# A change to a kernel

A Trainium2 kernel in Tile. Each change is traced through the code before it is run; then its result is given, and at the end why.

## The inputs

From the reference program:

~~~python
D_MODEL = 1024
BATCH = 1
SEQ = 1024
DEPTH = 2
N_A_LAYERS = DEPTH // 2
N_B_LAYERS = DEPTH - N_A_LAYERS
M_EXPAND = 2
M_D_INNER = M_EXPAND * D_MODEL
M_HEADDIM = 64
M_HEADS = M_D_INNER // M_HEADDIM
M_GROUPS = 4
M_D_STATE = 128
M_D_CONV = 4
M_CHUNK = 128
M_CONV_DIM = M_D_INNER + 2 * M_GROUPS * M_D_STATE
M_IN_DIM = 2 * M_D_INNER + 2 * M_GROUPS * M_D_STATE + M_HEADS
SB_HEAD_DIM = 64
SB_HEADS = D_MODEL // SB_HEAD_DIM
SB_WIDTH = SB_HEADS * SB_HEAD_DIM
SB_BLOCK = 128
EPS = 1e-6
kernel_name = 'yoco_mamba2_stickbreaking_adaln'
_drawn_inputs = setup_inputs
def setup_inputs(seed: int = 0) -> dict:
    key = jax.random.key(seed)
    ks = jax.random.split(key, 24)
    f32 = jnp.float32
    def nrm(k, shape, fan_in, mult=1.0):
        return jax.random.normal(k, shape, f32) * (mult * fan_in ** -0.5)
    def gain(k, shape):
        return 1.0 + 0.05 * jax.random.normal(k, shape, f32)
    def small(k, shape):
        return 0.01 * jax.random.normal(k, shape, f32)
    x = jax.random.normal(ks[0], (BATCH, SEQ, D_MODEL), f32)
    c = jax.random.normal(ks[1], (BATCH, D_MODEL), f32)
    ada_w = nrm(ks[2], (DEPTH, D_MODEL, 3 * D_MODEL), D_MODEL, 0.5)
    ada_b = small(ks[3], (DEPTH, 3 * D_MODEL))
    norm_g = gain(ks[4], (DEPTH, D_MODEL))
    m_in_w = nrm(ks[5], (N_A_LAYERS, D_MODEL, M_IN_DIM), D_MODEL)
    m_conv_w = nrm(ks[6], (N_A_LAYERS, M_D_CONV, M_CONV_DIM), M_D_CONV)
    m_conv_b = small(ks[7], (N_A_LAYERS, M_CONV_DIM))
    dt0 = jnp.exp(jax.random.uniform(ks[8], (N_A_LAYERS, M_HEADS), f32,
                                     np.log(1e-3).astype(np.float32), np.log(1e-1).astype(np.float32)))
    m_dt_bias = dt0 + jnp.log(-jnp.expm1(-dt0))
    m_a_log = jnp.log(jax.random.uniform(ks[9], (N_A_LAYERS, M_HEADS), f32, 1.0, 16.0))
    m_d = 1.0 + 0.1 * jax.random.normal(ks[10], (N_A_LAYERS, M_HEADS), f32)
    m_norm_g = gain(ks[11], (N_A_LAYERS, M_D_INNER))
    m_out_w = nrm(ks[12], (N_A_LAYERS, M_D_INNER, D_MODEL), M_D_INNER)
    kv_ada_w = nrm(ks[13], (D_MODEL, 2 * D_MODEL), D_MODEL, 0.5)
    kv_ada_b = small(ks[14], (2 * D_MODEL,))
    kv_norm_g = gain(ks[15], (D_MODEL,))
    kv_w = nrm(ks[16], (D_MODEL, 2 * SB_WIDTH), D_MODEL)
    sb_in_w = nrm(ks[17], (N_B_LAYERS, D_MODEL, 2 * SB_WIDTH), D_MODEL)
    sb_out_w = nrm(ks[18], (N_B_LAYERS, SB_WIDTH, D_MODEL), SB_WIDTH)
    final_g = gain(ks[19], (D_MODEL,))
    return {'x': x, 'c': c, 'ada_w': ada_w, 'ada_b': ada_b, 'norm_g': norm_g,
            'm_in_w': m_in_w, 'm_conv_w': m_conv_w, 'm_conv_b': m_conv_b,
            'm_dt_bias': m_dt_bias, 'm_a_log': m_a_log, 'm_d': m_d,
            'm_norm_g': m_norm_g, 'm_out_w': m_out_w,
            'kv_ada_w': kv_ada_w, 'kv_ada_b': kv_ada_b, 'kv_norm_g': kv_norm_g, 'kv_w': kv_w,
            'sb_in_w': sb_in_w, 'sb_out_w': sb_out_w, 'final_g': final_g}
def setup_inputs(seed=0):
    import zlib
    import numpy as np
    out = dict(_drawn_inputs(seed))
    spreads = {}
    factors = {'ada_b': 4.536,
     'm_conv_b': 8.0,
     'm_d': 2.99,
     'm_norm_g': 3.998,
     'kv_ada_b': 8.0,
     'kv_norm_g': 7.829}
    for name, (base, spread) in spreads.items():
        noise = np.random.default_rng([zlib.crc32(name.encode()), seed]).standard_normal(out[name].shape)
        drawn = base * np.exp(spread * noise) if base else spread * noise
        out[name] = __import__('jax').numpy.asarray(drawn.astype(out[name].dtype))
    for name, factor in factors.items():
        out[name] = (out[name] * factor).astype(out[name].dtype)
    return out
~~~

## The kernel

This version passes the check below. Parts that the changes do not touch are left out, as marked.

~~~python
from contextlib import ExitStack
import numpy as np
import concourse.bacc as _bacc
import concourse.bass as bass
import concourse.tile as _tile
from concourse import mybir
from concourse._compat import with_exitstack
from concourse.bass_utils import run_bass_kernel_spmd as _run
from concourse.masks import make_identity
F32 = mybir.dt.float32
F32R = mybir.dt.float32r
AF = mybir.ActivationFunctionType
ALU = mybir.AluOpType
PSUM = bass.MemoryType.PSUM
DRAM = bass.MemoryType.DRAM
P = 128
D = 1024
T = 1024
ND = D // P
NH = 2
HT = T // NH
DI = 2048
G = 4
HPG = 8
NC_ = T // P
CPH = HT // P
EPS = 1e-6
LAG = 3
AVD = 1
NPRE = 5
VEC = {}
_o = 0
for _n, _w in (("c", 8), ("b_sh0", 8), ("b_sc0", 8), ("b_ga0", 8), ("b_kvsh", 8), ("b_kvsc", 8),
               ("b_sh1", 8), ("b_sc1", 8), ("b_ga1", 8), ("g0", 8), ("g1", 8), ("gkv", 8),
               ("gfin", 8), ("gm", 16), ("cw", 96), ("cb", 24), ("dsk", 16), ("dtb", 32),
               ("alog", 32)):
    VEC[_n] = (_o, _w)
    _o += _w
NV = _o
def f(ap):
    return ap.bitcast(F32)
@with_exitstack
def tile_trunk(ctx, tc, xT, vec, ada0, adar, wxbc, wwave, wdt, wz, wmo, wk, wv, wq, wqz, wso, out,
               dbg=None):
    nc = tc.nc
    V, S, Q, E, Y = nc.vector, nc.scalar, nc.gpsimd, nc.tensor, nc.sync
    def pool(es, name, bufs=1, **kw):
        return es.enter_context(tc.tile_pool(name=name, bufs=bufs, reuse_waits="tile", **kw))
    const = pool(ctx, "const")
    ident = const.tile([P, P], F32, name="ident")
    make_identity(nc, ident)
    ones = const.tile([P, P], F32, name="ones")
    Q.memset(ones, 1.0)
    tri = const.tile([P, P], F32, name="tri")
    Q.affine_select(out=tri, in_=ones, pattern=[[1, P]], compare_op=ALU.is_ge, fill=0.0, base=0,
                    channel_multiplier=-1)
    epsb = const.tile([P, 1], F32, name="epsb")
    Q.memset(epsb, EPS)
    vt = const.tile([P, NV], F32, name="vt")
    Y.dma_start(out=vt, in_=vec)
    def vv(n, i=None, m=1):
        o, w = VEC[n]
        if i is None:
            return vt[:, o:o + w]
        return vt[:, o + i:o + i + m]
    xs_d = [tc.dram_tile([6, P, T], F32, name=f"xs_d{g}") for g in range(G)]
    ac_d = tc.dram_tile([NC_ * 32, P], F32, name="ac_d")
    ea_d = tc.dram_tile([NC_ * 32, P], F32, name="ea_d")
    ys_d = [[tc.dram_tile([4, P, HT], F32, name=f"ys_d{g}_{hf}") for hf in range(NH)] for g in range(G)]
    x1_d = [[tc.dram_tile([P, HT], F32, name=f"x1_d{d}_{hf}") for hf in range(NH)] for d in range(ND)]
    kd_d = [[tc.dram_tile([P, T], F32, name=f"kd_d{p}_{a}") for a in range(2)] for p in range(8)]
    kl_d = [tc.dram_tile([P, T], F32, name=f"kl_d{p}") for p in range(8)]
    vs_d = [tc.dram_tile([4, P, 8, 256], F32, name=f"vs_d{c}") for c in range(2)]
    gs_d = [[tc.dram_tile([P, HT], F32, name=f"gs_d{p}_{hf}") for hf in range(NH)] for p in range(8)]
    mod = const.tile([P, 8, 8], F32, name="mod")
    SH0, SC0, GA0, KSH, KSC, SH1, SC1, GA1 = range(8)
    cact = const.tile([P, 8], F32, name="cact")
    V.tensor_scalar(out=vv("b_sc0"), in0=vv("b_sc0"), scalar1=1.0, scalar2=None, op0=ALU.add)
    S.activation(cact, vv("c"), AF.Silu)
    tc.keep_in_program_order(S.preload_act_table_set("natural_log_exp_and_others"))
    act = pool(ctx, "act", bufs=32)
    pmm = pool(ctx, "pmm", bufs=2, space=PSUM)
    wp = {}
    def weight_pools(es, n, nr, nw):
        wp["r"] = pool(es, f"wraw{n}", bufs=nr)
        wp["h"] = pool(es, f"whp{n}", bufs=nw)
        wp["l"] = pool(es, f"wlp{n}", bufs=nw)
    esw = ctx.enter_context(ExitStack())
    weight_pools(esw, 0, 2, 2)
    esy = esw.enter_context(ExitStack())
    pdt = pool(esy, "pdtv")
    dtv, wdv, acv, eev, nac = [pdt.tile([P, NC_, 32], F32, name=n)
                               for n in ("dtv", "wdv", "acv", "eev", "nac")]
    def xi(m):
        return (m // 4, m % 4) if m < 16 else (m % 4, 4 + (m - 16) // 4)
    def act_tile(name):
        return act.tile([P, HT], F32R, tag="a", name=name)
    def mm_tile(name):
        return pmm.tile([P, HT], F32, tag="mm", name=name)
    def load_w(src, name, shape=(8, P), parts=1):
        r = wp["r"].tile([P, *shape], F32, tag="r", name="r" + name)
        Y.dma_start(out=r, in_=src)
        h = wp["h"].tile([P, *shape], F32R, tag="h", name="h" + name)
        l = wp["l"].tile([P, *shape], F32R, tag="l", name="l" + name)
        n = shape[0] // parts
        for i in range(0, shape[0], n):
            S.copy(h[:, i:i + n, :], r[:, i:i + n, :])
            V.tensor_tensor(out=l[:, i:i + n, :], in0=r[:, i:i + n, :], in1=f(h[:, i:i + n, :]),
                            op=ALU.subtract)
        return h, l
    def mm3(ps, wh, wl, xh, xl, first, last):
        E.matmul(ps, wh, xh, start=first, stop=False)
        E.matmul(ps, wh, xl, start=False, stop=False)
        E.matmul(ps, wl, xh, start=False, stop=last)
    def mm3r(ps, xh, xl, wh, wl, first, last):
        E.matmul(ps, xh, wh, start=first, stop=False)
        E.matmul(ps, xh, wl, start=False, stop=False)
        E.matmul(ps, xl, wh, start=False, stop=last)
    def inv_rms(ps, r, t, n):
        S.activation(r, ps, AF.Ln, bias=epsb, scale=1.0 / n)
        S.activation(r, r, AF.Exp, scale=-0.5)
        refine(ps, r, t, n)
    def refine(ps, r, t, n):
        V.scalar_tensor_tensor(out=t, in0=r, scalar=-0.5 / n, in1=r, op0=ALU.mult, op1=ALU.mult)
        V.scalar_tensor_tensor(out=t, in0=ps, scalar=n * EPS, in1=t, op0=ALU.add, op1=ALU.mult)
        V.scalar_tensor_tensor(out=r, in0=t, scalar=1.5, in1=r, op0=ALU.add, op1=ALU.mult)
    def modulate(tp, x, rb, s, b, hi, lo, name):
        hx = tp.tile([P, HT], F32, tag="hx", name="hx" + name)
        V.scalar_tensor_tensor(out=hx, in0=x, scalar=s, in1=rb, op0=ALU.mult, op1=ALU.mult)
        S.activation(hi, hx, AF.Identity, bias=b)
        V.scalar_tensor_tensor(out=lo, in0=hx, scalar=b, in1=f(hi), op0=ALU.add, op1=ALU.subtract)
    def store_dbg(name, ap_out, tile_):
        if dbg and name in dbg:
            Y.dma_start(out=ap_out(dbg[name]), in_=tile_)
    h0 = [[None] * NH for _ in range(ND)]
    with ExitStack() as es:
        pp = pool(es, "pp1", bufs=3, space=PSUM)
        es0 = es.enter_context(ExitStack())
        px = pool(es0, "px")
        tp = pool(es0, "tp1", bufs=2)
        pada = pool(es0, "pada0", bufs=2)
        ET = mybir.EngineType
        ms = es0.enter_context(ExitStack())
        ms.enter_context(tc.manual_schedule(engines={ET.PE, ET.Activation, ET.Pool}))
        xt = [[px.tile([P, HT], F32, name=f"x{d}_{hf}") for hf in range(NH)] for d in range(ND)]
        def load_x(hf):
            for d in range(ND):
                Y.dma_start(out=xt[d][hf], in_=xT[d, :, hf * HT:(hf + 1) * HT])
        load_x(0)
        NW = 3
        KP = 6
        a0s, wws = [], []
        for d in range(ND):
            a0 = pada.tile([P, 8, 256], F32, tag="a0", name=f"a0_{d}", bufs=4)
            Y.dma_start(out=a0, in_=ada0[d])
            ww = pada.tile([P, NW, P], F32, tag="ww", name=f"ww{d}", bufs=4)
            Y.dma_start(out=ww, in_=wwave[d])
            a0s.append(a0)
            wws.append(ww)
            if d == 0:
                load_x(1)
        rbs = [px.tile([P, HT], F32, name=f"rbx{hf}") for hf in range(NH)]
        pas, whl, accs = {}, {}, {}
        sps = [mm_tile(f"ssx{hf}") for hf in range(NH)]
        def square_sum(hf, ds):
            for d in ds:
                sq = [tp.tile([P, HT], F32, tag="sq", name=f"sq{d}_{hf}_{i}", bufs=6) for i in range(2)]
                for i in range(2):
                    S.activation(sq[i], xt[d + i][hf], AF.Square)
                V.tensor_tensor(out=sq[0], in0=sq[0], in1=sq[1], op=ALU.add)
                E.matmul(sps[hf], ones, sq[0], start=d == 0, stop=d == ND - 2)
        def gemv(d):
            a0 = a0s[d]
            acc = pada.tile([P, 256], F32, tag="acc0", name=f"acc0_{d}", bufs=3)
            accs[d] = acc
            V.tensor_scalar(out=acc, in0=a0[:, 0, :], scalar1=cact[:, 0:1], scalar2=None, op0=ALU.mult)
            for k in range(1, KP):
                V.scalar_tensor_tensor(out=acc, in0=a0[:, k, :], scalar=cact[:, k:k + 1], in1=acc,
                                       op0=ALU.mult, op1=ALU.add)
            for k in range(KP, 8):
                S.activation(a0[:, k, :], a0[:, k, :], AF.Identity, scale=cact[:, k:k + 1])
            Q.tensor_tensor(out=a0[:, KP, :], in0=a0[:, KP, :], in1=a0[:, 7, :], op=ALU.add)
            Q.tensor_tensor(out=acc, in0=a0[:, KP, :], in1=acc, op=ALU.add)
            wh = pada.tile([P, NW, P], F32R, tag="wwh", name=f"wwh{d}", bufs=4)
            wl = pada.tile([P, NW, P], F32R, tag="wwl", name=f"wwl{d}", bufs=4)
            S.copy(wh, wws[d])
            V.tensor_tensor(out=wl, in0=wws[d], in1=f(wh), op=ALU.subtract)
            whl[d] = wh, wl
        def columns(d):
            acc = accs.pop(d)
            pa = mm_tile(f"pa0_{d}")
            for i in range(2):
                E.matmul(pa[:, i:i + 1], acc[:, i * P:(i + 1) * P], ones[:, 0:1], start=True, stop=True)
            V.scalar_tensor_tensor(out=mod[:, SC0, d:d + 1], in0=pa[:, 1:2], scalar=vv("b_sc0", d),
                                   in1=vv("g0", d), op0=ALU.add, op1=ALU.mult)
            V.tensor_tensor(out=mod[:, SH0, d:d + 1], in0=pa[:, 0:1], in1=vv("b_sh0", d), op=ALU.add)
        def scaled(d, hf):
            Q.tensor_tensor(out=xt[d][hf], in0=xt[d][hf], in1=rbs[hf], op=ALU.mult)
        def modulate0(d, hf):
            hx = tp.tile([P, HT], F32, tag="hx", name=f"hx0_{d}_{hf}", bufs=3)
            S.activation(hx, xt[d][hf], AF.Identity, bias=mod[:, SH0, d:d + 1],
                         scale=mod[:, SC0, d:d + 1])
            hi, lo = h0[d][hf]
            S.copy(hi, hx)
            V.tensor_tensor(out=lo, in0=hx, in1=f(hi), op=ALU.subtract)
        for hf in range(NH):
            for d in range(ND):
                h0[d][hf] = (act_tile(f"h0h{d}_{hf}"), act_tile(f"h0l{d}_{hf}"))
        wave = [pp.tile([P, T], F32, tag="pr", name=f"prw{m}") for m in range(NW)]
        square_sum(0, (0, 2, 4, 6))
        inv_rms(sps[0], rbs[0], tp.tile([P, HT], F32, tag="rt", name="rt0"), D)
        gemv(0)
        scaled(0, 0)
        square_sum(1, (0, 2, 4, 6))
        columns(0)
        inv_rms(sps[1], rbs[1], tp.tile([P, HT], F32, tag="rt", name="rt1"), D)
        scaled(0, 1)
        gemv(1)
        for d in range(ND):
            for hf in range(NH):
                modulate0(d, hf)
                if d + 1 < ND:
                    scaled(d + 1, hf)
            if d + 2 < ND:
                gemv(d + 2)
            if 0 < d < ND - 1:
                columns(d + 1)
            for hf in range(NH):
                if d == 0 and hf == 1:
                    columns(1)
                for m in range(NW):
                    mm3(wave[m][:, hf * HT:(hf + 1) * HT], whl[d][0][:, m, :], whl[d][1][:, m, :],
                        *h0[d][hf], d == 0, d == ND - 1)
        ms.close()
        es0.close()
        px = pool(es, "pdt")
        pc = pool(es, "pc", bufs=3)
        pada = pool(es, "pada", bufs=2)
        def conv(m, ps):
            ac = pc.tile([P, T], F32, tag="cv", name=f"cv{m}")
            S.activation(ac, ps, AF.Identity, bias=vv("cb", m), scale=vv("cw", m * 4 + 3))
            for i in range(1, 4):
                V.scalar_tensor_tensor(out=ac[:, i:], in0=ps[:, :T - i], scalar=vv("cw", m * 4 + 3 - i),
                                       in1=ac[:, i:], op0=ALU.mult, op1=ALU.add)
            sv = pc.tile([P, T], F32, tag="sv", name=f"sv{m}")
            S.activation(sv, ac, AF.Silu)
            Y.dma_start(out=xs_d[xi(m)[0]][xi(m)[1]], in_=sv)
        def ada_rest(i):
            acc = pada.tile([P, D], F32, tag="acc", name=f"acc{i}")
            for k in range(8):
                r = pada.tile([P, D], F32, tag="ar", name=f"ar{i}_{k}", bufs=3)
                Y.dma_start(out=r, in_=adar[i, k])
                if k == 0:
                    V.tensor_scalar(out=acc, in0=r, scalar1=cact[:, 0:1], scalar2=None, op0=ALU.mult)
                else:
                    V.scalar_tensor_tensor(out=acc, in0=r, scalar=cact[:, k:k + 1], in1=acc,
                                           op0=ALU.mult, op1=ALU.add)
            pa = mm_tile(f"pa{i}")
            for d in range(ND):
                E.matmul(pa[:, d:d + 1], acc[:, d * P:(d + 1) * P], ones[:, 0:1], start=True, stop=True)
            bn, gn = ((GA0, "b_ga0", None), (KSH, "b_kvsh", None), (KSC, "b_kvsc", "gkv"),
                      (SH1, "b_sh1", None), (SC1, "b_sc1", "g1"), (GA1, "b_ga1", None))[i][1:]
            dst = mod[:, (GA0, KSH, KSC, SH1, SC1, GA1)[i], :]
            if gn is None:
                V.tensor_tensor(out=dst, in0=pa[:, 0:8], in1=vv(bn), op=ALU.add)
            else:
                V.scalar_tensor_tensor(out=dst, in0=pa[:, 0:8], scalar=1.0, in1=vv(bn), op0=ALU.add,
                                       op1=ALU.add)
                V.tensor_tensor(out=dst, in0=dst, in1=vv(gn), op=ALU.mult)
        def do_dt():
            raw = wp["r"].tile([P, 8, 32], F32, tag="r", name="rdt")
            Y.dma_start(out=raw, in_=wdt)
            wd = wp["h"].tile([P, 8, 64], F32R, tag="h", name="hdt")
            S.copy(wd[:, :, 0:32], raw)
            V.tensor_tensor(out=wd[:, :, 32:64], in0=raw, in1=f(wd[:, :, 0:32]), op=ALU.subtract)
            sb = px.tile([64, T], F32, tag="sq", name="dtsb")
            for hf in range(NH):
                ps = mm_tile(f"prdt{hf}")
                for k in range(ND):
                    E.matmul(ps[:64], wd[:, k, :], h0[k][hf][0], start=k == 0, stop=False)
                    E.matmul(ps[:64], wd[:, k, :], h0[k][hf][1], start=False, stop=k == ND - 1)
                S.copy(sb[:, hf * HT:(hf + 1) * HT], ps[:64])
            pt = mm_tile("ptdt")
            for c in range(NC_):
                E.transpose(pt[:, c * 64:(c + 1) * 64], sb[:, c * P:(c + 1) * P], ident[:64, :64])
            ptv = pt.rearrange("p (c k) -> p c k", k=64)
            sh = [P, NC_, 32]
            def tl(n):
                return px.tile(sh, F32, tag="dt" + n, name="dt" + n)
            u = tl("u")
            V.tensor_tensor(out=u, in0=ptv[:, :, 0:32],
                            in1=vv("dtb").unsqueeze(1).to_broadcast(sh), op=ALU.add)
            V.tensor_tensor(out=u, in0=ptv[:, :, 32:64], in1=u, op=ALU.add)
            e = tl("e")
            S.activation(e, u, AF.Abs)
            S.activation(e, e, AF.Exp, scale=-1.0)
            q = tl("q")
            V.tensor_scalar(out=q, in0=e, scalar1=2.0, scalar2=None, op0=ALU.add)
            V.reciprocal(out=q, in_=q)
            V.tensor_tensor(out=e, in0=e, in1=q, op=ALU.mult)
            z2 = tl("z2")
            V.tensor_tensor(out=z2, in0=e, in1=e, op=ALU.mult)
            V.tensor_scalar(out=q, in0=z2, scalar1=1.0 / 17, scalar2=None, op0=ALU.mult)
            for n in (15, 13, 11, 9, 7, 5, 3):
                V.scalar_tensor_tensor(out=q, in0=q, scalar=1.0 / n, in1=z2, op0=ALU.add, op1=ALU.mult)
            V.scalar_tensor_tensor(out=q, in0=q, scalar=1.0, in1=e, op0=ALU.add, op1=ALU.mult)
            V.tensor_scalar(out=u, in0=u, scalar1=0.0, scalar2=None, op0=ALU.max)
            V.scalar_tensor_tensor(out=dtv, in0=q, scalar=2.0, in1=u, op0=ALU.mult, op1=ALU.add)
            an = px.tile([P, 32], F32, name="an")
            S.activation(an, vv("alog"), AF.Exp)
            a = tl("a")
            V.scalar_tensor_tensor(out=a, in0=dtv, scalar=-1.0, in1=an.unsqueeze(1).to_broadcast(sh),
                                   op0=ALU.mult, op1=ALU.mult)
            pa = mm_tile("pacum")
            a2 = a.rearrange("p c h -> p (c h)")
            E.matmul(pa[:, 0:256], tri, a2, start=True, stop=True)
            E.matmul(pa[:, 256:512], ones, a2, start=True, stop=True)
            V.tensor_copy(acv.rearrange("p c h -> p (c h)"), pa[:, 0:256])
            V.tensor_tensor(out=a2, in0=pa[:, 256:512], in1=acv.rearrange("p c h -> p (c h)"),
                            op=ALU.subtract)
            S.activation(eev.rearrange("p c h -> p (c h)"), pa[:, 256:512], AF.Exp)
            S.activation(a, a, AF.Exp)
            V.tensor_tensor(out=wdv, in0=a, in1=dtv, op=ALU.mult)
            V.tensor_scalar(out=nac, in0=acv, scalar1=-1.0, scalar2=None, op0=ALU.mult)
            pt2 = mm_tile("ptac")
            act2 = px.tile([P, 2, P], F32, name="act2")
            eat2 = px.tile([P, 2, P], F32, name="eat2")
# ... lines 328 to 340 left out
        for m in range(NW):
            raw = pc.tile([P, T], F32, tag="rw", name=f"rw{m}", bufs=2)
            S.copy(raw, wave[m])
            conv(m, raw)
        for n, m in enumerate(todo):
            wh, wl = ws.pop(m) if m in ws else load_w(wxbc[m], f"x{m}")
            ps = pp.tile([P, T], F32, tag="pr", name=f"pr{m}")
# ... lines 348 to 357 left out
        Y.dma_start(out=dbg["dt"], in_=dtv)
        Y.dma_start(out=dbg["ac"], in_=acv)
        Y.dma_start(out=dbg["wd"], in_=wdv)
        Y.dma_start(out=dbg["mod"], in_=mod)
# ... lines 362 to 365 left out
    with ExitStack() as es:
# ... lines 367 to 371 left out
        ppt = pool(es, "p2t", space=PSUM)
        def zproj(g, hf, j, dst):
            wh, wl = load_w(wz[4 * g + j], f"z{g}_{hf}_{j}")
            ps = mm_tile(f"pz{g}_{hf}_{j}")
            for k in range(ND):
                mm3(ps, wh[:, k, :], wl[:, k, :], *h0[k][hf], k == 0, k == ND - 1)
                if k == ND - 1:
                    S.copy(dst, ps)
                yield
        def load_g(g, hf):
            n = f"{g}_{hf}"
            hs = slice(hf * HT, (hf + 1) * HT)
            xg = pw.tile([P, 4, HT], F32, tag="xg", name="xg" + n)
            Y.dma_start(out=xg, in_=xs_d[g][0:4, :, hs].rearrange("j p t -> p j t"))
            bt = pq.tile([P, HT], F32, tag="bt", name="bt" + n)
            Y.dma_start(out=bt, in_=xs_d[g][4, :, hs])
            ct = pq.tile([P, HT], F32, tag="ct", name="ct" + n)
            Y.dma_start(out=ct, in_=xs_d[g][5, :, hs])
            sz = pw.tile([P, 4, HT], F32, tag="sz", name="sz" + n)
            y = pw.tile([P, 4, HT], F32, tag="y", name="y" + n)
            return dict(g=g, hf=hf, xg=xg, bt=bt, ct=ct, sz=sz, y=y)
        st = [pst.tile([P, 512], F32, name=f"st{g}") for g in range(G)]
        def chunk_a(u, c):
# ... lines 395 to 401 left out
            lm = pq.tile(sh3, F32, tag="lm", name="lm" + n, bufs=3)
            Y.dma_start(out=lm, in_=ac_d[r0:r0 + 8, :].rearrange("h t -> (h t)").partition_broadcast(P)
                        .rearrange("p (h t) -> p h t", t=P))
            eb = pq.tile([P, 4, P], F32, tag="eb", name="eb" + n)
# ... lines 406 to 412 left out
            px = ppt.tile([P, 512], F32, tag="px", name="px" + n)
            for j in range(4):
                E.transpose(px[:, j * P:(j + 1) * P], xg[:, j, cs], ident)
            pb = ppt.tile([P, 2 * P], F32, tag="pb", name="pb" + n)
# ... lines 417 to 419 left out
            xd = pq.tile([P, HPG, 64], F32, tag="xd", name="xd" + n)
# ... lines 421 to 423 left out
            if c < NC_ - 1:
                xw = pq.tile([P, HPG, 64], F32, tag="xw", name="xw" + n)
                V.tensor_tensor(out=xw, in0=px3, op=ALU.mult,
                                in1=wdv[:, c, hsl].unsqueeze(2).to_broadcast([P, HPG, 64]))
                bs = pq.tile([P, P], F32, tag="bs", name="bs" + n)
# ... lines 429 to 431 left out
        def chunk_b(u, c, xd, xw, bs, lm, eb):
# ... lines 433 to 437 left out
            if c < NC_ - 1:
                ps = ppt.tile([P, 512], F32, tag="ps", name="ps" + n)
                E.matmul(ps, bs, xw.rearrange("p h k -> p (h k)"), start=True, stop=True)
            if c > 0:
                yo = ppt.tile([P, 4, P], F32, tag="yo", name="yo" + n)
# ... lines 443 to 453 left out
            yd = ppt.tile([P, 4, P], F32, tag="yd", name="yd" + n)
# ... lines 455 to 461 left out
        def gate(u, last):
# ... lines 463 to 467 left out
            sq = pw.tile([P, HT], F32, tag="sq", name=f"sq{n}", bufs=1)
            for j in range(4):
# ... lines 470 to 474 left out
                else:
                    sj = pw.tile([P, HT], F32, tag="sq2", name=f"sq{n}_{j}")
# ... lines 477 to 479 left out
        def norm_store(u, sq):
            g, hf, y = u["g"], u["hf"], u["y"]
            n = f"{g}_{hf}"
            hs = slice(hf * HT, (hf + 1) * HT)
            ps = ppt.tile([P, HT], F32, tag="rs", name="rs" + n)
            E.matmul(ps, ones, sq, start=True, stop=True)
            r = pw.tile([P, HT], F32, tag="rb", name="rb" + n, bufs=1)
            inv_rms(ps, r, pw.tile([P, HT], F32, tag="sq2", name="rt" + n), 512)
            for j in range(4):
                V.scalar_tensor_tensor(out=y[:, j, :], in0=y[:, j, :], scalar=vv("gm", 4 * g + j), in1=r,
                                       op0=ALU.mult, op1=ALU.mult)
                Y.dma_start(out=ys_d[g][hf][j], in_=y[:, j, :])
# ... lines 492 to 531 left out
    with ExitStack() as es:
        px1 = pool(es, "px1")
        tp = pool(es, "tp3", bufs=2)
        bact = pool(es, "bact", bufs=16)
        pp = pool(es, "pp3", space=PSUM)
        def b_tile(name):
            return bact.tile([P, HT], F32R, tag="b", name=name)
        def load_y(hf):
# ... lines 540 to 544 left out
            for k in range(16):
                hi, lo = yy[k]
                r = pyr.tile([P, HT], F32, tag="yr", name=f"yr{k}_{hf}")
# ... lines 548 to 556 left out
        for hf in range(NH):
            hs = slice(hf * HT, (hf + 1) * HT)
            yy = ynext
            sqs = pxa.tile([P, HT], F32, tag="sqs", name=f"sqs1_{hf}")
            for d in range(ND):
                xr = (pxa if hf == 0 and d < 2 else px1).tile([P, HT], F32, name=f"x1_{d}_{hf}")
# ... lines 563 to 574 left out
                else:
                    sq = tp.tile([P, HT], F32, tag="hx", name=f"sq1_{d}_{hf}")
# ... lines 577 to 580 left out
            ps = pp.tile([P, HT], F32, tag="ss", name=f"ss1_{hf}")
            E.matmul(ps, ones, sqs, start=True, stop=True)
            rb[hf] = px1.tile([P, HT], F32, name=f"rb1_{hf}")
            inv_rms(ps, rb[hf], tp.tile([P, HT], F32, tag="hx", name=f"rt1_{hf}"), D)
# ... lines 585 to 595 left out
        for hf in range(NH):
            hs = slice(hf * HT, (hf + 1) * HT)
            for m in range(8):
# ... lines 599 to 602 left out
                kh = tp.tile([P, HT], F32R, tag="kh", name=f"kh{m}_{hf}")
                kl = tp.tile([P, HT], F32R, tag="kl", name=f"kl{m}_{hf}")
# ... lines 605 to 610 left out
            for ch in range(2):
                ps = [pp.tile([P, 512], F32, tag=f"v{s}", name=f"pv{s}_{ch}_{hf}") for s in range(4)]
# ... lines 613 to 620 left out
                for s in range(4):
                    vt_ = tp.tile([P, 4, 256], F32R, tag="vs", name=f"vs{s}_{ch}_{hf}")
# ... lines 623 to 647 left out
    def split_g(hf, k, g):
        hi, lo = act_tile(f"gh{k}_{hf}"), act_tile(f"gl{k}_{hf}")
        S.copy(hi, g)
        V.tensor_tensor(out=lo, in0=g, in1=f(hi), op=ALU.subtract)
        gg[hf][k] = hi, lo
    def load_gs(hf, k):
        r = pg.tile([P, HT], F32, tag="gr", name=f"gr{k}_{hf}")
        Y.dma_start(out=r, in_=gs_d[k][hf])
        split_g(hf, k, r)
    with ExitStack() as es:
        pa = pool(es, "p5", bufs=2)
        pp = pool(es, "pp5", bufs=2, space=PSUM)
        def qproj(p):
            wh, wl = load_w(wq[p], f"q{p}", parts=4)
            qa = pa.tile([P, T], F32R, tag="qa", name=f"qa{p}")
            qb = pa.tile([P, T], F32R, tag="qb", name=f"qb{p}")
# ... lines 664 to 677 left out
        def zproj1(p):
            wh, wl = load_w(wqz[p], f"qz{p}", parts=4)
            szs[p] = [None] * NH
            for hf in range(NH):
                sz = pa.tile([P, HT], F32, tag="sz", name=f"qsz{p}_{hf}")
# ... lines 683 to 690 left out
        def oproj(d):
            if d < NPRE:
                t = pg.tile([P, HT], F32, tag="x2", name=f"x2_{d}", bufs=NPRE)
# ... lines 694 to 704 left out
        def load_head(p, a):
            kd = pa.tile([P, T], F32R, tag="kd", name=f"kd{p}_{a}")
            Y.dma_start(out=f(kd), in_=kd_d[p][a])
            vv_ = pa.tile([P, 8, P], F32R, tag="vv", name=f"vv{p}_{a}")
            Y.dma_start(out=f(vv_), in_=vs_d[p // 4][p % 4, :, :, a * P:(a + 1) * P])
            return kd, vv_
        def load_kl(p):
            kl = pa.tile([P, T], F32R, tag="klt", name=f"klt{p}")
            Y.dma_start(out=f(kl), in_=kl_d[p])
            return kl
        def scores(p, a, i):
# ... lines 716 to 721 left out
            kp = pa.tile([P, T + 1], F32, tag="kp", name="kp" + n, bufs=LAG + 1)
            be = pa.tile([P, T], F32, tag="be", name="be" + n, bufs=LAG + 1)
            for c0 in range(0, w, HT):
                c1 = min(w, c0 + HT)
                ps = pp.tile([P, HT], F32, tag="sc", name=f"sc{n}_{c0}", bufs=2)
# ... lines 727 to 740 left out
        def transposes(p, a, i, be, ah, al):
            n = f"{p}_{a}_{i}"
            tc_ = slice((i % 2) * P, (i % 2 + 1) * P)
            for b0 in range(0, i + 1, 4):
                m = min(4, i + 1 - b0)
                ps = pp.tile([P, 4, P], F32, tag="at", name=f"at{n}_{b0}", bufs=3)
                for j in range(m):
                    E.transpose(ps[:, j, :], be[:, (b0 + j) * P:(b0 + j + 1) * P], ident)
                hi, lo = ah[b0 // 4][:, 0:m, tc_], al[b0 // 4][:, 0:m, tc_]
                S.copy(hi, ps[:, 0:m, :])
                V.tensor_tensor(out=lo, in0=ps[:, 0:m, :], in1=f(hi), op=ALU.subtract)
        def av(p, a, t, ah, al):
            n = f"{p}_{a}_{t}"
            vv_, g = heads[p, a][1], gs[p]
            ps = pp.tile([P, 256], F32, tag="av", name="av" + n, bufs=1)
# ... lines 756 to 763 left out
            tmp = pa.tile([P, 256], F32, tag="ot", name="ot" + n)
# ... lines 765 to 774 left out
        es.enter_context(tc.manual_schedule(engines={mybir.EngineType.PE}))
        qs, szs, heads, kls, gs = {}, {}, {}, {}, {}
        for _ in qproj(0):
# ... lines 778 to 780 left out
        def filler():
            for p in range(8):
                if p < 7:
                    yield from qproj(p + 1)
                yield from zproj1(p)
            for k in range(7):
                load_gs(1, k)
            for d in range(NPRE + 1):
                yield from oproj(d)
        fl = filler()
        for _ in range(8):
# ... lines 792 to 795 left out
        for n in range(len(steps) + LAG + AVD):
# ... lines 797 to 799 left out
            if 0 <= m < len(steps):
                p, a, i = steps[m]
                t = i // 2
                if i % 2 == 0:
                    rows[p, a, t] = [[pa.tile([P, 4, 256], F32R, tag=tg, name=f"{tg}{p}_{a}_{t}_{b}", bufs=3)
# ... lines 805 to 812 left out
            if n < len(steps):
                p, a, i = steps[n]
                if n % 8 == 0:
                    if a == 0:
                        gs[p] = pa.tile([P, T], F32, tag="g", name=f"g{p}", bufs=1)
# ... lines 818 to 825 left out
        for _ in fl:
# ... lines 827 to 833 left out
    with ExitStack() as es:
# ... lines 835 to 838 left out
        def keep_w(d):
            r = pf.tile([P, 8, P], F32, tag="wr", name=f"rs{d}")
            Y.dma_start(out=r, in_=wso[d])
            h = pw.tile([P, 8, P], F32R, name=f"hs{d}")
            l = pw.tile([P, 8, P], F32R, name=f"ls{d}")
            S.copy(h, r)
            V.tensor_tensor(out=l, in0=r, in1=f(h), op=ALU.subtract)
            wos[d] = h, l
        def finish(hf, c0, c1, ds, x2, r):
            for d, t in zip(ds, x2):
                V.scalar_tensor_tensor(out=t, in0=t, scalar=vv("gfin", d), in1=r, op0=ALU.mult,
                                       op1=ALU.mult)
                Y.dma_start(out=out[d, :, hf * HT + c0:hf * HT + c1], in_=t)
                yield
# ... lines 853 to 856 left out
        for hf, c0, c1, ds in ((1, 0, 512, (0, 5, 1, 2, 3, 4, 6, 7)), (0, 0, 256, (6, 7, 0, 1, 2, 3, 4, 5)),
# ... lines 858 to 862 left out
            sqs = pf.tile(sh, F32, tag="sqs", name="sqs2_" + n)
            pss = pp.tile([P, HT], F32, tag="ss", name="ss2_" + n)[:, 0:w]
            x2 = []
            if hf == 0:
                x2t = pf.tile([P, 8, w], F32, tag="x2q", name="x2_" + n)
            for i, d in enumerate(ds):
# ... lines 869 to 872 left out
                else:
                    t = pf.tile(sh, F32, tag=f"x2_{d}", name=f"x2_{d}", bufs=1)
# ... lines 875 to 878 left out
                elif hf == 1:
                    ps = mm_tile(f"ps{d}_{n}")
                else:
                    ps = pp.tile([P, HT], F32, tag="pq", name=f"ps{d}_{n}", bufs=4)[:, 0:w]
                if hf == 1 and d < NPRE:
                    mm3(ps, w7[0][:, d, :], w7[1][:, d, :], *gg[1][7], True, True)
                elif hf == 1 and d == NPRE:
                    mm3(ps, part[d][1][:, 7, :], part[d][2][:, 7, :], *gg[1][7], False, True)
                else:
                    if d not in wos:
                        keep_w(d)
                    wh, wl = wos[d]
                    for k in range(ND):
                        h, l = gg[hf][k]
                        mm3(ps, wh[:, k, :], wl[:, k, :], h[:, c0:c1], l[:, c0:c1], k == 0, k == ND - 1)
                V.scalar_tensor_tensor(out=t, in0=ps, scalar=mod[:, GA1, d:d + 1], in1=t, op0=ALU.mult,
                                       op1=ALU.add)
                x2.append(t)
                if i == 0:
                    S.activation(sqs, t, AF.Square)
                else:
                    sq = pf.tile(sh, F32, tag="sq", name=f"sq2_{d}_{n}")
# ... lines 901 to 903 left out
                if last:
                    S.activation(t, t, AF.Identity, scale=vv("gfin", d))
                if hf == 1 and d == 4:
                    tc.keep_in_program_order(S.preload_act_table_set("natural_log_exp_and_others"))
                    for k in range(7):
                        load_gs(0, k)
                next(done, None)
            E.matmul(pss, ones, sqs, start=True, stop=False)
            E.matmul(pss, ones, sq, start=False, stop=True)
            r = pf.tile(sh, F32, tag="rb", name="rb2_" + n)
            inv_rms(pss, r, pf.tile(sh, F32, tag="sq", name="rt2_" + n), D)
# ... lines 915 to 921 left out
def _col_tiles(w):
    k, m = w.shape
    return np.ascontiguousarray(w.reshape(k // P, P, m // P, P).transpose(2, 1, 0, 3))
def layout(x, c, ada_w, ada_b, norm_g, m_in_w, m_conv_w, m_conv_b, m_dt_bias, m_a_log, m_d,
           m_norm_g, m_out_w, kv_ada_w, kv_ada_b, kv_norm_g, kv_w, sb_in_w, sb_out_w, final_g):
    con = np.ascontiguousarray
    def cols(v):
        return v.reshape(-1, P).T
    a = {}
    a["xT"] = con(x[0].T).reshape(ND, P, T)
    w_in = m_in_w[0]
    w_xbc = _col_tiles(w_in[:, DI:DI + 3072])
    cw = m_conv_w[0].reshape(4, 24, P).transpose(2, 1, 0).reshape(P, 96)
    dsk = np.repeat(m_d[0].reshape(16, 2).T, 64, axis=0)
    vec = np.zeros((P, NV), np.float32)
    for n, v in (("c", cols(c[0])),
                 ("b_sh0", cols(ada_b[0, :D])), ("b_sc0", cols(ada_b[0, D:2 * D])),
                 ("b_ga0", cols(ada_b[0, 2 * D:])),
                 ("b_kvsh", cols(kv_ada_b[:D])), ("b_kvsc", cols(kv_ada_b[D:])),
                 ("b_sh1", cols(ada_b[1, :D])), ("b_sc1", cols(ada_b[1, D:2 * D])),
                 ("b_ga1", cols(ada_b[1, 2 * D:])),
                 ("g0", cols(norm_g[0])), ("g1", cols(norm_g[1])), ("gkv", cols(kv_norm_g)),
                 ("gfin", cols(final_g)), ("gm", cols(m_norm_g[0])), ("cw", cw),
                 ("cb", cols(m_conv_b[0])), ("dsk", dsk),
                 ("dtb", np.broadcast_to(m_dt_bias[0], (P, 32))),
                 ("alog", np.broadcast_to(m_a_log[0], (P, 32)))):
        o, w = VEC[n]
        vec[:, o:o + w] = v
    a["vec"] = vec
    a["ada0"] = con(ada_w[0, :, :2 * D].reshape(8, P, 2, ND, P).transpose(3, 1, 0, 2, 4)
                    ).reshape(ND, P, 8, 256)
    a["adar"] = con(np.stack([ada_w[0, :, 2 * D:], kv_ada_w[:, :D], kv_ada_w[:, D:],
                              ada_w[1, :, :D], ada_w[1, :, D:2 * D], ada_w[1, :, 2 * D:]])
                    ).reshape(6, 8, P, D)
    a["wxbc"] = w_xbc
    a["wwave"] = con(w_xbc[:3].transpose(2, 1, 0, 3))
    a["wdt"] = con(w_in[:, 5120:].reshape(8, P, 32).transpose(1, 0, 2))
    a["wz"] = _col_tiles(w_in[:, :DI])
    a["wmo"] = con(_col_tiles(m_out_w[0]).reshape(8, P, 2, 8, P).transpose(2, 0, 1, 3, 4))
    a["wk"] = _col_tiles(kv_w[:, :D])
    a["wv"] = con(kv_w[:, D:].reshape(4, 2, P, 2, 512).transpose(3, 0, 2, 1, 4))
    a["wq"] = _col_tiles(sb_in_w[0][:, :D])
    a["wqz"] = _col_tiles(sb_in_w[0][:, D:])
    a["wso"] = _col_tiles(sb_out_w[0])
    return a
ORDER = ["xT", "vec", "ada0", "adar", "wxbc", "wwave", "wdt", "wz", "wmo", "wk", "wv", "wq", "wqz",
         "wso"]
def kernel(**inputs):
    arrays = layout(**{k: np.asarray(v) for k, v in inputs.items()})
    nc = _bacc.Bacc("TRN2", target_bir_lowering=False, num_devices=1)
    args = [nc.dram_tensor(n, arrays[n].shape, mybir.dt.from_np(arrays[n].dtype),
                           kind="ExternalInput").ap() for n in ORDER]
    out = nc.dram_tensor("out", (ND, P, T), F32, kind="ExternalOutput").ap()
    with _tile.TileContext(nc, schedule_with_timeline_sim=True) as tc:
        tile_trunk(tc, *args, out)
    r = _run(nc, [arrays], core_ids=[0])
    o = np.asarray(r.results[0]["out"]).reshape(D, T)
    return np.ascontiguousarray(o.T)[None]
~~~

## The check

Each version is built for the chip and then run in the instruction-level simulator with its race detector on. The run must end, and the outputs must be finite and agree with the reference within bounds. A version can fail by a data race, a semaphore race, a deadlock, NaN or inf, wrong values, a read of memory that it has not written, or a refusal by the build. The simulator fills memory that was never written with NaN and refuses most reads of bytes that still belong to an earlier tile. Tile gives a tile its slot at its first write; tiles of one tag take their slots in the order in which the code first writes them, while other ready work may be reordered; a deadlock over slots is found when the kernel is built.

## Change 1, to the kernel above

~~~diff
--- before.py
+++ after.py
@@ -30,7 +30,7 @@
 NPRE = 5
 VEC = {}
 _o = 0
-for _n, _w in (("c", 8), ("b_sh0", 8), ("b_sc0", 8), ("b_ga0", 8), ("b_kvsh", 8), ("b_kvsc", 8),
+for _n, _w in (("b_sh0", 8), ("b_sc0", 8), ("b_ga0", 8), ("b_kvsh", 8), ("b_kvsc", 8),
                ("b_sh1", 8), ("b_sc1", 8), ("b_ga1", 8), ("g0", 8), ("g1", 8), ("gkv", 8),
                ("gfin", 8), ("gm", 16), ("cw", 96), ("cb", 24), ("dsk", 16), ("dtb", 32),
                ("alog", 32)):
@@ -40,7 +40,7 @@
 def f(ap):
     return ap.bitcast(F32)
 @with_exitstack
-def tile_trunk(ctx, tc, xT, vec, ada0, adar, wxbc, wwave, wdt, wz, wmo, wk, wv, wq, wqz, wso, out,
+def tile_trunk(ctx, tc, xT, c, vec, ada0, adar, wxbc, wwave, wdt, wz, wmo, wk, wv, wq, wqz, wso, out,
                dbg=None):
     nc = tc.nc
     V, S, Q, E, Y = nc.vector, nc.scalar, nc.gpsimd, nc.tensor, nc.sync
@@ -57,12 +57,12 @@
     epsb = const.tile([P, 1], F32, name="epsb")
     Q.memset(epsb, EPS)
     vt = const.tile([P, NV], F32, name="vt")
-    Y.dma_start(out=vt, in_=vec)
     def vv(n, i=None, m=1):
         o, w = VEC[n]
         if i is None:
             return vt[:, o:o + w]
         return vt[:, o + i:o + i + m]
+    c_d = tc.dram_tile([8, P], F32, name="c_d")
     xs_d = [tc.dram_tile([6, P, T], F32, name=f"xs_d{g}") for g in range(G)]
     ac_d = tc.dram_tile([NC_ * 32, P], F32, name="ac_d")
     ea_d = tc.dram_tile([NC_ * 32, P], F32, name="ea_d")
@@ -74,9 +74,9 @@
     gs_d = [[tc.dram_tile([P, HT], F32, name=f"gs_d{p}_{hf}") for hf in range(NH)] for p in range(8)]
     mod = const.tile([P, 8, 8], F32, name="mod")
     SH0, SC0, GA0, KSH, KSC, SH1, SC1, GA1 = range(8)
-    cact = const.tile([P, 8], F32, name="cact")
-    V.tensor_scalar(out=vv("b_sc0"), in0=vv("b_sc0"), scalar1=1.0, scalar2=None, op0=ALU.add)
-    S.activation(cact, vv("c"), AF.Silu)
+    c8 = const.tile([8, P], F32, name="c8")
+    Y.dma_start(out=c8, in_=c)
+    S.activation(c8, c8, AF.Silu)
     tc.keep_in_program_order(S.preload_act_table_set("natural_log_exp_and_others"))
     act = pool(ctx, "act", bufs=32)
     pmm = pool(ctx, "pmm", bufs=2, space=PSUM)
@@ -135,6 +135,7 @@
     h0 = [[None] * NH for _ in range(ND)]
     with ExitStack() as es:
         pp = pool(es, "pp1", bufs=3, space=PSUM)
+        crow = pool(es, "pcr").tile([P, D], F32, name="crow")
         es0 = es.enter_context(ExitStack())
         px = pool(es0, "px")
         tp = pool(es0, "tp1", bufs=2)
@@ -143,24 +144,27 @@
         ms = es0.enter_context(ExitStack())
         ms.enter_context(tc.manual_schedule(engines={ET.PE, ET.Activation, ET.Pool}))
         xt = [[px.tile([P, HT], F32, name=f"x{d}_{hf}") for hf in range(NH)] for d in range(ND)]
-        def load_x(hf):
+        for hf in range(NH):
             for d in range(ND):
                 Y.dma_start(out=xt[d][hf], in_=xT[d, :, hf * HT:(hf + 1) * HT])
-        load_x(0)
+                if hf == 0 and d == 3:
+                    Y.dma_start(out=c_d, in_=c8)
+            if hf == 0:
+                Y.dma_start(out=crow, in_=c_d.rearrange("j p -> (j p)").partition_broadcast(P))
+                Y.dma_start(out=vt, in_=vec)
+                V.scalar_tensor_tensor(out=vv("b_sc0"), in0=vv("b_sc0"), scalar=1.0, in1=vv("g0"),
+                                       op0=ALU.add, op1=ALU.mult)
         NW = 3
-        KP = 6
         a0s, wws = [], []
         for d in range(ND):
-            a0 = pada.tile([P, 8, 256], F32, tag="a0", name=f"a0_{d}", bufs=4)
+            a0 = pada.tile([P, 2, D], F32, tag="a0", name=f"a0_{d}", bufs=4)
             Y.dma_start(out=a0, in_=ada0[d])
-            ww = pada.tile([P, NW, P], F32, tag="ww", name=f"ww{d}", bufs=4)
+            ww = pada.tile([P, NW, P], F32, tag="ww", name=f"ww{d}", bufs=3)
             Y.dma_start(out=ww, in_=wwave[d])
             a0s.append(a0)
             wws.append(ww)
-            if d == 0:
-                load_x(1)
         rbs = [px.tile([P, HT], F32, name=f"rbx{hf}") for hf in range(NH)]
-        pas, whl, accs = {}, {}, {}
+        whl = {}
         sps = [mm_tile(f"ssx{hf}") for hf in range(NH)]
         def square_sum(hf, ds):
             for d in ds:
@@ -170,30 +174,18 @@
                 V.tensor_tensor(out=sq[0], in0=sq[0], in1=sq[1], op=ALU.add)
                 E.matmul(sps[hf], ones, sq[0], start=d == 0, stop=d == ND - 2)
         def gemv(d):
-            a0 = a0s[d]
-            acc = pada.tile([P, 256], F32, tag="acc0", name=f"acc0_{d}", bufs=3)
-            accs[d] = acc
-            V.tensor_scalar(out=acc, in0=a0[:, 0, :], scalar1=cact[:, 0:1], scalar2=None, op0=ALU.mult)
-            for k in range(1, KP):
-                V.scalar_tensor_tensor(out=acc, in0=a0[:, k, :], scalar=cact[:, k:k + 1], in1=acc,
-                                       op0=ALU.mult, op1=ALU.add)
-            for k in range(KP, 8):
-                S.activation(a0[:, k, :], a0[:, k, :], AF.Identity, scale=cact[:, k:k + 1])
-            Q.tensor_tensor(out=a0[:, KP, :], in0=a0[:, KP, :], in1=a0[:, 7, :], op=ALU.add)
-            Q.tensor_tensor(out=acc, in0=a0[:, KP, :], in1=acc, op=ALU.add)
+            for i, m in enumerate((SH0, SC0)):
+                a = a0s[d][:, i, :]
+                V.scalar_tensor_tensor(out=a, in0=a, scalar=1.0, in1=crow, op0=ALU.mult, op1=ALU.mult,
+                                       accum_out=mod[:, m, d:d + 1])
             wh = pada.tile([P, NW, P], F32R, tag="wwh", name=f"wwh{d}", bufs=4)
             wl = pada.tile([P, NW, P], F32R, tag="wwl", name=f"wwl{d}", bufs=4)
             S.copy(wh, wws[d])
-            V.tensor_tensor(out=wl, in0=wws[d], in1=f(wh), op=ALU.subtract)
+            (Q if d > 1 else V).tensor_tensor(out=wl, in0=wws[d], in1=f(wh), op=ALU.subtract)
             whl[d] = wh, wl
-        def columns(d):
-            acc = accs.pop(d)
-            pa = mm_tile(f"pa0_{d}")
-            for i in range(2):
-                E.matmul(pa[:, i:i + 1], acc[:, i * P:(i + 1) * P], ones[:, 0:1], start=True, stop=True)
-            V.scalar_tensor_tensor(out=mod[:, SC0, d:d + 1], in0=pa[:, 1:2], scalar=vv("b_sc0", d),
-                                   in1=vv("g0", d), op0=ALU.add, op1=ALU.mult)
-            V.tensor_tensor(out=mod[:, SH0, d:d + 1], in0=pa[:, 0:1], in1=vv("b_sh0", d), op=ALU.add)
+            S.activation(mod[:, SC0, d:d + 1], mod[:, SC0, d:d + 1], AF.Identity, scale=vv("g0", d),
+                         bias=vv("b_sc0", d))
+            S.activation(mod[:, SH0, d:d + 1], mod[:, SH0, d:d + 1], AF.Identity, bias=vv("b_sh0", d))
         def scaled(d, hf):
             Q.tensor_tensor(out=xt[d][hf], in0=xt[d][hf], in1=rbs[hf], op=ALU.mult)
         def modulate0(d, hf):
@@ -208,12 +200,12 @@
                 h0[d][hf] = (act_tile(f"h0h{d}_{hf}"), act_tile(f"h0l{d}_{hf}"))
         wave = [pp.tile([P, T], F32, tag="pr", name=f"prw{m}") for m in range(NW)]
         square_sum(0, (0, 2, 4, 6))
+        square_sum(1, (0, 2))
         inv_rms(sps[0], rbs[0], tp.tile([P, HT], F32, tag="rt", name="rt0"), D)
+        square_sum(1, (4, 6))
+        scaled(0, 0)
+        inv_rms(sps[1], rbs[1], tp.tile([P, HT], F32, tag="rt", name="rt1"), D)
         gemv(0)
-        scaled(0, 0)
-        square_sum(1, (0, 2, 4, 6))
-        columns(0)
-        inv_rms(sps[1], rbs[1], tp.tile([P, HT], F32, tag="rt", name="rt1"), D)
         scaled(0, 1)
         gemv(1)
         for d in range(ND):
@@ -223,11 +215,7 @@
                     scaled(d + 1, hf)
             if d + 2 < ND:
                 gemv(d + 2)
-            if 0 < d < ND - 1:
-                columns(d + 1)
             for hf in range(NH):
-                if d == 0 and hf == 1:
-                    columns(1)
                 for m in range(NW):
                     mm3(wave[m][:, hf * HT:(hf + 1) * HT], whl[d][0][:, m, :], whl[d][1][:, m, :],
                         *h0[d][hf], d == 0, d == ND - 1)
@@ -246,25 +234,18 @@
             S.activation(sv, ac, AF.Silu)
             Y.dma_start(out=xs_d[xi(m)[0]][xi(m)[1]], in_=sv)
         def ada_rest(i):
-            acc = pada.tile([P, D], F32, tag="acc", name=f"acc{i}")
-            for k in range(8):
-                r = pada.tile([P, D], F32, tag="ar", name=f"ar{i}_{k}", bufs=3)
-                Y.dma_start(out=r, in_=adar[i, k])
-                if k == 0:
-                    V.tensor_scalar(out=acc, in0=r, scalar1=cact[:, 0:1], scalar2=None, op0=ALU.mult)
-                else:
-                    V.scalar_tensor_tensor(out=acc, in0=r, scalar=cact[:, k:k + 1], in1=acc,
-                                           op0=ALU.mult, op1=ALU.add)
-            pa = mm_tile(f"pa{i}")
+            dst = mod[:, (GA0, KSH, KSC, SH1, SC1, GA1)[i], :]
             for d in range(ND):
-                E.matmul(pa[:, d:d + 1], acc[:, d * P:(d + 1) * P], ones[:, 0:1], start=True, stop=True)
+                r = pada.tile([P, D], F32, tag="ar", name=f"ar{i}_{d}", bufs=3)
+                Y.dma_start(out=r, in_=adar[i, d])
+                V.scalar_tensor_tensor(out=r, in0=r, scalar=1.0, in1=crow, op0=ALU.mult, op1=ALU.mult,
+                                       accum_out=dst[:, d:d + 1])
             bn, gn = ((GA0, "b_ga0", None), (KSH, "b_kvsh", None), (KSC, "b_kvsc", "gkv"),
                       (SH1, "b_sh1", None), (SC1, "b_sc1", "g1"), (GA1, "b_ga1", None))[i][1:]
-            dst = mod[:, (GA0, KSH, KSC, SH1, SC1, GA1)[i], :]
             if gn is None:
-                V.tensor_tensor(out=dst, in0=pa[:, 0:8], in1=vv(bn), op=ALU.add)
+                V.tensor_tensor(out=dst, in0=dst, in1=vv(bn), op=ALU.add)
             else:
-                V.scalar_tensor_tensor(out=dst, in0=pa[:, 0:8], scalar=1.0, in1=vv(bn), op0=ALU.add,
+                V.scalar_tensor_tensor(out=dst, in0=dst, scalar=1.0, in1=vv(bn), op0=ALU.add,
                                        op1=ALU.add)
                 V.tensor_tensor(out=dst, in0=dst, in1=vv(gn), op=ALU.mult)
         def do_dt():
@@ -934,8 +915,7 @@
     cw = m_conv_w[0].reshape(4, 24, P).transpose(2, 1, 0).reshape(P, 96)
     dsk = np.repeat(m_d[0].reshape(16, 2).T, 64, axis=0)
     vec = np.zeros((P, NV), np.float32)
-    for n, v in (("c", cols(c[0])),
-                 ("b_sh0", cols(ada_b[0, :D])), ("b_sc0", cols(ada_b[0, D:2 * D])),
+    for n, v in (("b_sh0", cols(ada_b[0, :D])), ("b_sc0", cols(ada_b[0, D:2 * D])),
                  ("b_ga0", cols(ada_b[0, 2 * D:])),
                  ("b_kvsh", cols(kv_ada_b[:D])), ("b_kvsc", cols(kv_ada_b[D:])),
                  ("b_sh1", cols(ada_b[1, :D])), ("b_sc1", cols(ada_b[1, D:2 * D])),
@@ -948,11 +928,11 @@
         o, w = VEC[n]
         vec[:, o:o + w] = v
     a["vec"] = vec
-    a["ada0"] = con(ada_w[0, :, :2 * D].reshape(8, P, 2, ND, P).transpose(3, 1, 0, 2, 4)
-                    ).reshape(ND, P, 8, 256)
-    a["adar"] = con(np.stack([ada_w[0, :, 2 * D:], kv_ada_w[:, :D], kv_ada_w[:, D:],
-                              ada_w[1, :, :D], ada_w[1, :, D:2 * D], ada_w[1, :, 2 * D:]])
-                    ).reshape(6, 8, P, D)
+    a["c"] = c.reshape(8, P)
+    a["ada0"] = con(ada_w[0, :, :2 * D].T.reshape(2, ND, P, D).transpose(1, 2, 0, 3))
+    a["adar"] = con(np.stack([ada_w[0, :, 2 * D:].T, kv_ada_w[:, :D].T, kv_ada_w[:, D:].T,
+                              ada_w[1, :, :D].T, ada_w[1, :, D:2 * D].T, ada_w[1, :, 2 * D:].T])
+                    ).reshape(6, ND, P, D)
     a["wxbc"] = w_xbc
     a["wwave"] = con(w_xbc[:3].transpose(2, 1, 0, 3))
     a["wdt"] = con(w_in[:, 5120:].reshape(8, P, 32).transpose(1, 0, 2))
@@ -964,7 +944,7 @@
     a["wqz"] = _col_tiles(sb_in_w[0][:, D:])
     a["wso"] = _col_tiles(sb_out_w[0])
     return a
-ORDER = ["xT", "vec", "ada0", "adar", "wxbc", "wwave", "wdt", "wz", "wmo", "wk", "wv", "wq", "wqz",
+ORDER = ["xT", "c", "vec", "ada0", "adar", "wxbc", "wwave", "wdt", "wz", "wmo", "wk", "wv", "wq", "wqz",
          "wso"]
 def kernel(**inputs):
     arrays = layout(**{k: np.asarray(v) for k, v in inputs.items()})
~~~

### Trace

1. Hunks, in order.
 - `VEC` loses `c` (8 columns); signature gains `c`.
 - The `vec` DMA moves later; DRAM tile `c_d` [8,128] is added.
 - `cact` becomes `c8` [8,128]; the early `b_sc0` +1 goes.
 - Pool `pcr` holds `crow` [128,1024].
 - The x loads gain the `c_d` store, the `crow` load, the `vt` load and a new `b_sc0` op. `a0` is reshaped to [P,2,D]; `ww` goes from 4 bufs to 3.
 - `gemv` uses `accum_out` into `mod`; `columns` and its `mm` tiles go; `wl` moves to Pool for d > 1.
 - The prologue is reordered.
 - `ada_rest` uses `accum_out`; its `acc` and `pa` go.
 - `layout` and `ORDER` follow.

2. Host names. `ORDER` starts "xT", "c", "vec" and the signature starts `xT, c, vec`, so `*args` lines up. `a["c"] = c.reshape(8, P)` takes (1,1024) to (8,128). Is `c` overwritten before `Y.dma_start(out=c8, in_=c)`? The only earlier use as a loop name is in the `vs_d` comprehension, which has its own scope. The `vec` list loses "c" exactly as `VEC` does, so no KeyError arises and the offsets agree (NV 320 → 312).

3. The path of c. `c8[j,p]` = c[128j+p]; Silu runs in place on 8 partitions from partition 0. `c_d` receives it, and `c_d.rearrange("j p -> (j p)").partition_broadcast(P)` gives crow[p,k] = silu(c[k]) in all partitions. Who orders the DRAM write before the broadcast read? The Trainium skill's DMA page says that two DMAs on one queue are not ordered and that the completion semaphore is what orders them. `c_d` is a pool-tracked DRAM tile, so the write-read pair is a tracked dependency, and the issuing queue waits for it. No stale read is found.

4. The moved `vt` load. Which reads of `vt` come before it in the code? The old early ones, `vv("b_sc0")` and `vv("c")`, are both removed. `vv` itself is only a slicing function. The first remaining reader is the new `V.scalar_tensor_tensor(out=vv("b_sc0"), ...)` right after the DMA; `gemv` reads `g0`, `b_sc0` and `b_sh0` after it. The write precedes every printed reader.

5. The algebra of shift and scale.
 - `ada_w[0,:,:2D].T` is (2048,1024); `reshape(2,ND,P,D).transpose(1,2,0,3)` gives [d,p,i,k] = W[k, i·1024+128d+p], of shape (8,128,2,1024). That matches `a0` [P,2,D].
 - i=0 is the shift and i=1 the scale, matching `(SH0, SC0)`.
 - Old: SC0 = (s + b + 1)·g0. New: b' = (b+1)·g0, then Identity with scale g0 and bias b', that is s·g0 + (b+1)·g0. Equal. SH0 = s + b_sh0. Equal.
 - Does `b_sc0` get its +1 twice? The old `tensor_scalar` is deleted, so only once.

6. `accum_out`. Each call multiplies a 1024-wide row by `crow`, in place, and sends the accumulator to one [P,1] column of `mod`. Operands are fp32 in SBUF, `a` and `crow` both starting at partition 0, so no quadrant mismatch arises. The Trainium skill describes the accumulator output as a main instruction plus an accumulator read whose output is where the accumulator goes; that is a write, so the unwritten `mod` column is not an input. That this form adds along the free axis, rather than reducing by op1, is not stated for `scalar_tensor_tensor`; the reduction wanted here is a sum, and no printed line contradicts it. This stays open as a residual risk.

7. Who reads `mod` afterwards? ACT rewrites `mod[:, SC0, d:d+1]` and `mod[:, SH0, d:d+1]` in place after the two V writes, and `modulate0(d)` reads them on ACT later. In code order `gemv(0)` and `gemv(1)` precede the loop; `gemv(d+2)` is in trip d, and `modulate0(d+2)` comes two trips later. Trip 0 uses column 0, trip 5 issues gemv(7), trip 7 uses column 7. Same-engine read-after-write is covered by tracked dependencies on the same tile.

8. Slots in `pada0`.
 - `ww`, 3 bufs: ww3 needs ww0's readers, `S.copy(wh, wws[0])` and the V subtract of gemv(0). Does gemv(0) need anything issued after ww3 on SP? It needs a0_0, ww0, `crow` and `vt`, all earlier. ww5 waits on the Pool subtract of gemv(2), whose inputs are ww2 and wh2.
 - `a0`, 4 bufs: a0_4 waits on gemv(0)'s two V ops only.
 - `wwh`/`wwl`, 4 bufs: gemv(4), in trip 2, needs the matmuls of d=0, issued in trip 0. gemv(7), in trip 5, needs those of d=3. PE order has both earlier.

9. Do the fixed orders of ACT, Pool and PE form a cycle?
 - ACT: squares 0 (8), squares 1 (4), inv_rms 0, squares 1 (4), inv_rms 1, gemv(0), gemv(1), then trips. inv_rms 0 needs four PE sums already earlier on PE.
 - `sq` has 6 bufs, three pairs. Pair 4 waits for pair 1's V add and PE matmul; no later ACT op feeds those. Pair 7 waits likewise for pair 4.
 - Pool: scaled(0,0), scaled(0,1), scaled(1,0), scaled(1,1), then the gemv(2) subtract. That subtract needs ACT's copy of wh2, which follows modulate0(0,0) and (0,1). Those need only scaled(0,·), earlier on Pool.
 - Trip 1: ACT modulate0(1,·) needs scaled(1,·), issued before the gemv(2) subtract. Trip 5 has gemv(7); trip 7 has none. No cycle closes.
 - The Silu of `c8` waits only for its own small DMA, so the store to `c_d` and everything behind it on SP can proceed.

10. PSUM. `sps[0]` and `sps[1]` take the two `mm` slots, separate banks, so interleaving the two accumulation groups does not clear either's bits. Removing `pa0_d` and `pa{i}` only lessens demand on `mm`. `wave` takes three two-bank tiles as before: 6 + 2 = 8 banks.

11. Pool legality of `(Q if d > 1 else V).tensor_tensor(out=wl, ...)`: `wws[d]`, `f(wh)` and `wl` are all SBUF, written as float32r after an fp32 subtraction, the same dtypes as the V form. `wwl` slots are first written in code order 0..7 because gemv(d) is called in that order, though engines change from V to Pool after d=1; slot 0 is reused at d=4, after its PE readers.

12. SBUF in the first phase, bytes per partition.
 - act 65536; weights 24576; pdtv 5120; px 16·2048 + 2·2048 = 36864; tp 12288 + 6144 + 4096 = 22528.
 - pada0 32768 + 4608 + 6144 + 6144 = 49664; crow 4096.
 - const 1536 + 32 + 1248 + 256 + 512 = 3584.
 - Sum 211968, against about 212992 (208 KiB). The old sum was 212032 (pada0 54272, const 3136, no crow). The new total is smaller.
 - Second phase: `acc` (2·4096) goes and `crow` (4096) comes, a net fall. Later phases gain 448 bytes from `c8`; their totals are in lines left out.

13. `ada_rest`. adar[i,d,p,k] = W_i[k,128d+p], shape (6,8,128,1024), so `adar[i, d]` is [P,D] and the sum lands in `dst[:, d:d+1]`. For d = 0, 3 and 7, all eight columns are written before `dst` is read whole. The bias and gain ops now take `dst` from SBUF: (dst + 1 + b)·g for KSC and SC1, as before. `ar` has 3 bufs, each freed by one V op. The calls lie in left-out lines; they need `pada`, opened in the same `es` as `crow`, so `crow` is alive wherever `pada` is.

14. Weighing. Layout, algebra, slots, orders and first-phase space all close. The riskiest new access is the `crow` broadcast read of `c_d` just after its store, closed by `c_d` being a tracked `tc.dram_tile`. The remaining doubts are the reduction done by `accum_out` (wrong values) and 448 bytes in unseen later phases (a refusal). Neither is shown by a printed line, so a pass is expected.

Verdict before the run: it passes the check (chance of passing: 85 in 100).

### Result

The version passed the check.

## Why change 1 passed

A near version read memory that it had not written, or went out of bounds:

~~~text
RuntimeError: Attempt to read data for sbuf tensor vt_69 (id: 10) accessed memory that's uninitialized
~~~

From that version to this one:

~~~diff
--- before.py
+++ after.py
@@ -79,6 +79,4 @@
     S.activation(c8, c8, AF.Silu)
     tc.keep_in_program_order(S.preload_act_table_set("natural_log_exp_and_others"))
-    V.scalar_tensor_tensor(out=vv("b_sc0"), in0=vv("b_sc0"), scalar=1.0, in1=vv("g0"), op0=ALU.add,
-                           op1=ALU.mult)
     act = pool(ctx, "act", bufs=32)
     pmm = pool(ctx, "pmm", bufs=2, space=PSUM)
@@ -155,4 +153,6 @@
                 Y.dma_start(out=crow, in_=c_d.rearrange("j p -> (j p)").partition_broadcast(P))
                 Y.dma_start(out=vt, in_=vec)
+                V.scalar_tensor_tensor(out=vv("b_sc0"), in0=vv("b_sc0"), scalar=1.0, in1=vv("g0"),
+                                       op0=ALU.add, op1=ALU.mult)
         NW = 3
         a0s, wws = [], []
~~~

The easiest place to break was the late load of `vt`. The change moves `Y.dma_start(out=vt, in_=vec)` behind the first half of the x loads, although `vt` holds the bias and gain columns used later. The deciding rule, from the code and the message, is that a read traced before the only write of those bytes has no write to depend on.

The passing version places `V.scalar_tensor_tensor(out=vv("b_sc0"), ...)` directly after that load, so the operation depends on the DMA. Every printed reader of `vt`, such as `gemv`, comes later still.

The near version had the same operation above, after `S.preload_act_table_set(...)`, while the load stayed in the x loop. It read `b_sc0` and `g0` from a `vt` that nothing had filled. The message names tensor `vt_69` as uninitialized but no instruction; this operation is the only thing that the repair moves, and the repaired version passes, so it is the reader. Had its read been tolerated, the later DMA would have overwritten the result with the raw `b_sc0` (not run).

In the kernel before the change, the early `V.tensor_scalar` on `b_sc0` was safe because the `vec` load stood right after `vt` was made.

On a chip. No chip run of this version is shown, and a pass in the simulator leaves that open.

The trace in hindsight. The forecast was right. Step 4 decided it: it asked which reads of `vt` precede the moved load, found both old ones removed, and named the new `b_sc0` operation, right after the DMA, as first reader. That is exactly the order the near version broke. Recounted and holding: `VEC` 320 to 312 columns, first-phase space 212032 to 211968 bytes, 8 PSUM banks, and the slot trips of steps 8 and 9. Step 6 left open that `accum_out` sums along the row, and step 14 left open 448 bytes in unseen later phases; the pass settles both for the simulator and the build. Step 13 rested on left-out calls of `ada_rest`, and step 14 ranked the `crow` read as riskiest instead of `vt`.

To carry over. When a load is moved later in a Tile kernel, list every operation that reads or rewrites the tile in place, and check that each is written after the load. An in-place preparation step left above it reads unwritten bytes.
